# Expert outputs accumulated by indirect DMA straight into the residual rows in DRAM, with the final normalisation reworked to match

A Trainium2 kernel in raw Bass, reviewed for correctness before it was run.

## The reference

~~~python
import math
import jax
import jax.numpy as jnp
from jax import lax
import numpy as np
D_MODEL = 1024
BATCH = 1
SEQ = 1024
DEPTH = 1
CHUNK = 64
N_META = 16
D_MIX = D_MODEL
EPS = 1e-6
CONV_CH = D_MIX // 2
CONV_GROUPS = 8
CONV_K_MIX = 3
GDN_HEADS = 4
GDN_HEAD_DIM = 128
GDN_W = GDN_HEADS * GDN_HEAD_DIM
CONV_K_QKV = 4
GDN_CHUNK = CHUNK
PROJ_COLS = 3 * CONV_CH + 3 * GDN_W + GDN_W + 2 * GDN_HEADS
SPLIT_AT = [CONV_CH, 2 * CONV_CH, 3 * CONV_CH, 3 * CONV_CH + 3 * GDN_W,
            3 * CONV_CH + 4 * GDN_W, 3 * CONV_CH + 4 * GDN_W + GDN_HEADS]
N_GROUPS = 4
EXPERTS_PER_GROUP = 8
N_EXPERTS = N_GROUPS * EXPERTS_PER_GROUP
TOP_K = 2
D_EXPERT = D_MODEL // 2
EXPERT_BLOCK = 128
kernel_name = "hymba_conv_gdn_hmoe_layer"
def rms_norm(x, w):
    xf = x.astype(jnp.float32)
    y = xf * lax.rsqrt(jnp.mean(xf * xf, axis=-1, keepdims=True) + EPS)
    return (y * w.astype(jnp.float32)).astype(x.dtype)
def l2_normalize(x):
    xf = x.astype(jnp.float32)
    return xf * lax.rsqrt(jnp.sum(xf * xf, axis=-1, keepdims=True) + EPS)
def causal_depthwise_conv(x, w):
    K = w.shape[0]
    L = x.shape[1]
    xp = jnp.pad(x, ((0, 0), (K - 1, 0), (0, 0)))
    acc = xp[:, 0:L] * w[0]
    for j in range(1, K):
        acc = acc + xp[:, j:j + L] * w[j]
    return acc
def gated_delta_rule(q, k, v, g, beta):
    B, H, L, DK = q.shape
    DV = v.shape[-1]
    n_chunks = L // GDN_CHUNK
    def blocks(t):
        return t.reshape(B, H, n_chunks, GDN_CHUNK, *t.shape[3:])
    q, k, v, g, beta = (blocks(t) for t in (q * (DK ** -0.5), k, v, g, beta))
    g = jnp.cumsum(g, axis=-1)
    idx = jnp.arange(GDN_CHUNK)
    incl = idx[:, None] >= idx[None, :]
    strict = idx[:, None] > idx[None, :]
    decay = jnp.exp(jnp.where(incl, g[..., :, None] - g[..., None, :], -jnp.inf))
    kb = k * beta[..., None]
    lower = jnp.where(strict, jnp.einsum('bhnid,bhnjd->bhnij', kb, k) * decay, 0.0)
    eye = jnp.eye(GDN_CHUNK, dtype=q.dtype)
    rhs = jnp.concatenate([v * beta[..., None], kb * jnp.exp(g)[..., None]], axis=-1)
    sol = lax.linalg.triangular_solve(lower + eye, rhs, left_side=True, lower=True,
                                      unit_diagonal=True)
    u, w = sol[..., :DV], sol[..., DV:]
    intra = jnp.einsum('bhnid,bhnjd->bhnij', q, k) * decay
    g_last = g[..., -1]
    qg = q * jnp.exp(g)[..., None]
    kd = k * jnp.exp(g_last[..., None] - g)[..., None]
    a_last = jnp.exp(g_last)
    xs = tuple(jnp.moveaxis(t, 2, 0) for t in (qg, kd, u, w, intra, a_last))
    def step(S, inp):
        qg_c, kd_c, u_c, w_c, intra_c, a_c = inp
        v_new = u_c - jnp.einsum('bhik,bhkv->bhiv', w_c, S)
        o_c = (jnp.einsum('bhik,bhkv->bhiv', qg_c, S)
               + jnp.einsum('bhij,bhjv->bhiv', intra_c, v_new))
        S = S * a_c[..., None, None] + jnp.einsum('bhik,bhiv->bhkv', kd_c, v_new)
        return S, o_c
    S0 = jnp.zeros((B, H, DK, DV), q.dtype)
    _, o = lax.scan(step, S0, xs)
    return jnp.moveaxis(o, 0, 2).reshape(B, H, L, DV)
def hybrid_mixer(xn, w_in, conv_mix_w, conv_mix_norm_w, qkv_conv_w, a_log, dt_bias,
                 gdn_norm_w, w_out):
    B, L, _ = xn.shape
    proj = xn @ w_in
    gate_b, gate_c, u, qkv, z, a, b = jnp.split(proj, SPLIT_AT, axis=-1)
    y_a = gate_b * causal_depthwise_conv(gate_c * u, conv_mix_w)
    y_a = rms_norm(y_a.reshape(B, L, CONV_GROUPS, CONV_CH // CONV_GROUPS),
                   conv_mix_norm_w.reshape(CONV_GROUPS, CONV_CH // CONV_GROUPS))
    y_a = y_a.reshape(B, L, CONV_CH)
    qkv = jax.nn.silu(causal_depthwise_conv(qkv, qkv_conv_w))
    q, k, v = jnp.split(qkv, 3, axis=-1)
    q = l2_normalize(q.reshape(B, L, GDN_HEADS, GDN_HEAD_DIM))
    k = l2_normalize(k.reshape(B, L, GDN_HEADS, GDN_HEAD_DIM))
    v = v.reshape(B, L, GDN_HEADS, GDN_HEAD_DIM).astype(jnp.float32)
    beta = jax.nn.sigmoid(b.astype(jnp.float32))
    g = -jnp.exp(a_log.astype(jnp.float32)) * jax.nn.softplus(
        a.astype(jnp.float32) + dt_bias.astype(jnp.float32))
    pad = (-L) % GDN_CHUNK
    to_bhl = lambda t: jnp.pad(jnp.swapaxes(t, 1, 2),
                               [(0, 0), (0, 0), (0, pad)] + [(0, 0)] * (t.ndim - 3))
    o = gated_delta_rule(to_bhl(q), to_bhl(k), to_bhl(v), to_bhl(g), to_bhl(beta))
    o = jnp.swapaxes(o[:, :, :L], 1, 2).astype(xn.dtype)
    o = rms_norm(o, gdn_norm_w) * jax.nn.silu(z.reshape(B, L, GDN_HEADS, GDN_HEAD_DIM))
    y_b = o.reshape(B, L, GDN_W)
    return jnp.concatenate([y_a, y_b], axis=-1) @ w_out
def grouped_expert_ffn(xf, expert_idx, expert_w, w_gate, w_up, w_down):
    T, D = xf.shape
    n_assign = T * TOP_K
    n_blocks = (n_assign + N_EXPERTS * (EXPERT_BLOCK - 1) + EXPERT_BLOCK - 1) // EXPERT_BLOCK
    n_rows = n_blocks * EXPERT_BLOCK
    flat_e = expert_idx.reshape(-1).astype(jnp.int32)
    flat_w = expert_w.reshape(-1)
    flat_tok = jnp.arange(n_assign, dtype=jnp.int32) // TOP_K
    order = jnp.argsort(flat_e)
    sorted_e = flat_e[order]
    counts = jnp.bincount(flat_e, length=N_EXPERTS).astype(jnp.int32)
    padded = (counts + EXPERT_BLOCK - 1) // EXPERT_BLOCK * EXPERT_BLOCK
    pad_end = jnp.cumsum(padded)
    pad_start = pad_end - padded
    start = jnp.cumsum(counts) - counts
    dest = pad_start[sorted_e] + jnp.arange(n_assign, dtype=jnp.int32) - start[sorted_e]
    row_tok = jnp.full((n_rows,), T, jnp.int32).at[dest].set(flat_tok[order])
    row_w = jnp.zeros((n_rows,), xf.dtype).at[dest].set(flat_w[order].astype(xf.dtype))
    block_start = jnp.arange(n_blocks, dtype=jnp.int32) * EXPERT_BLOCK
    block_expert = jnp.minimum(jnp.searchsorted(pad_end, block_start, side='right'),
                               N_EXPERTS - 1).astype(jnp.int32)
    x_rows = jnp.concatenate([xf, jnp.zeros((1, D), xf.dtype)], axis=0)[row_tok]
    x_rows = x_rows.reshape(n_blocks, EXPERT_BLOCK, D)
    def expert_block(args):
        xb, e = args
        hid = jax.nn.silu(xb @ w_gate[e]) * (xb @ w_up[e])
        return hid @ w_down[e]
    y_rows = lax.map(expert_block, (x_rows, block_expert)).reshape(n_rows, D)
    out = jnp.zeros((T + 1, D), xf.dtype).at[row_tok].add(y_rows * row_w[:, None])
    return out[:T]
def hierarchical_moe(xn, w_group, b_group, w_router, b_router, w_gate, w_up, w_down):
    B, L, D = xn.shape
    xf = xn.reshape(-1, D)
    xr = xf.astype(jnp.float32)
    grp_prob = jax.nn.softmax(xr @ w_group.astype(jnp.float32) + b_group, axis=-1)
    p_grp, g_sel = lax.top_k(grp_prob, 1)
    exp_logits = jnp.einsum('td,dge->tge', xr, w_router.astype(jnp.float32)) + b_router
    exp_logits = jnp.take_along_axis(exp_logits, g_sel[:, :, None], axis=1)[:, 0]
    w_top, e_top = lax.top_k(jax.nn.softmax(exp_logits, axis=-1), TOP_K)
    w_top = w_top / jnp.sum(w_top, axis=-1, keepdims=True) * p_grp
    expert_idx = g_sel * EXPERTS_PER_GROUP + e_top
    y = grouped_expert_ffn(xf, expert_idx, w_top, w_gate, w_up, w_down)
    return y.reshape(B, L, D)
def setup_inputs(seed: int = 0) -> dict:
    key = jax.random.key(seed)
    ks = jax.random.split(key, 24)
    f32 = jnp.float32
    nrm = lambda k, shape, scale: jax.random.normal(k, shape, f32) * scale
    gain = lambda k, shape: 1.0 + 0.02 * jax.random.normal(k, shape, f32)
    dt = jnp.exp(jax.random.uniform(ks[8], (DEPTH, GDN_HEADS), f32,
                                    math.log(1e-3), math.log(1e-1)))
    dt_bias = dt + jnp.log(-jnp.expm1(-dt))
    a_log = jnp.log(jax.random.uniform(ks[7], (DEPTH, GDN_HEADS), f32, 1.0, 16.0))
    return {
        'x': jax.random.normal(ks[0], (BATCH, SEQ, D_MODEL), f32),
        'meta_tokens': nrm(ks[1], (N_META, D_MODEL), 1.0),
        'mix_norm_w': gain(ks[2], (DEPTH, D_MODEL)),
        'w_in': nrm(ks[3], (DEPTH, D_MODEL, PROJ_COLS), D_MODEL ** -0.5),
        'conv_mix_w': nrm(ks[4], (DEPTH, CONV_K_MIX, CONV_CH), CONV_K_MIX ** -0.5),
        'conv_mix_norm_w': gain(ks[5], (DEPTH, CONV_CH)),
        'qkv_conv_w': nrm(ks[6], (DEPTH, CONV_K_QKV, 3 * GDN_W), CONV_K_QKV ** -0.5),
        'a_log': a_log,
        'dt_bias': dt_bias,
        'gdn_norm_w': gain(ks[9], (DEPTH, GDN_HEAD_DIM)),
        'w_out': nrm(ks[10], (DEPTH, D_MIX, D_MODEL), D_MIX ** -0.5),
        'ffn_norm_w': gain(ks[11], (DEPTH, D_MODEL)),
        'w_group': nrm(ks[12], (DEPTH, D_MODEL, N_GROUPS), D_MODEL ** -0.5),
        'b_group': nrm(ks[13], (DEPTH, N_GROUPS), 0.01),
        'w_router': nrm(ks[14], (DEPTH, D_MODEL, N_GROUPS, EXPERTS_PER_GROUP), D_MODEL ** -0.5),
        'b_router': nrm(ks[15], (DEPTH, N_GROUPS, EXPERTS_PER_GROUP), 0.01),
        'w_gate': nrm(ks[16], (DEPTH, N_EXPERTS, D_MODEL, D_EXPERT), D_MODEL ** -0.5),
        'w_up': nrm(ks[17], (DEPTH, N_EXPERTS, D_MODEL, D_EXPERT), D_MODEL ** -0.5),
        'w_down': nrm(ks[18], (DEPTH, N_EXPERTS, D_EXPERT, D_MODEL), D_EXPERT ** -0.5),
        'final_norm_w': gain(ks[19], (D_MODEL,)),
    }
def reference(x, meta_tokens, mix_norm_w, w_in, conv_mix_w, conv_mix_norm_w, qkv_conv_w,
              a_log, dt_bias, gdn_norm_w, w_out, ffn_norm_w, w_group, b_group, w_router,
              b_router, w_gate, w_up, w_down, final_norm_w):
    B = x.shape[0]
    meta = jnp.broadcast_to(meta_tokens.astype(x.dtype)[None], (B, N_META, D_MODEL))
    h = jnp.concatenate([meta, x], axis=1)
    for layer in range(DEPTH):
        xn = rms_norm(h, mix_norm_w[layer])
        h = h + hybrid_mixer(xn, w_in[layer], conv_mix_w[layer], conv_mix_norm_w[layer],
                             qkv_conv_w[layer], a_log[layer], dt_bias[layer],
                             gdn_norm_w[layer], w_out[layer])
        xn = rms_norm(h, ffn_norm_w[layer])
        h = h + hierarchical_moe(xn, w_group[layer], b_group[layer], w_router[layer],
                                 b_router[layer], w_gate[layer], w_up[layer], w_down[layer])
    out = rms_norm(h, final_norm_w)
    return out[:, N_META:]
_drawn_inputs = setup_inputs
def setup_inputs(seed=0):
    import zlib
    import numpy as np
    out = dict(_drawn_inputs(seed))
    spreads = {}
    factors = {'conv_mix_norm_w': 8.118,
     'gdn_norm_w': 12.555,
     'b_group': 33.129,
     'b_router': 25.236,
     'final_norm_w': 8.064,
     'ffn_norm_w': 4.712}
    for name, (base, spread) in spreads.items():
        noise = np.random.default_rng([zlib.crc32(name.encode()), seed]).standard_normal(out[name].shape)
        drawn = base * np.exp(spread * noise) if base else spread * noise
        out[name] = jnp.asarray(drawn.astype(out[name].dtype))
    for name, factor in factors.items():
        out[name] = (out[name] * factor).astype(out[name].dtype)
    return out
~~~

## The kernel before

This version passed the check below.

Parts that the change does not touch are left out, as marked.

~~~python
from contextlib import ExitStack
import numpy as np
import concourse.bass as bass
from concourse import mybir
F32 = mybir.dt.float32
I32 = mybir.dt.int32
F32R = mybir.dt.float32r
ALU = mybir.AluOpType
ACT = mybir.ActivationFunctionType
AX_X = mybir.AxisListType.X
D = 1024
META = 16
L = META + 1024
KD = D // 128
C = 104
NC = L // C
NB = NC // 2
H = 4
KINDS = 7
Z, GC, UU, GB, Q, K, V = range(KINDS)
PIECE = [(0, 348), (348, 346), (694, 346)]
LEVELS = 7
GROUPS = [range(0, 4), range(4, 8), range(8, 10)]
E = 32
NG = 4
EPG = E // NG
CAP = 128
OVER = (2 * L - 1) // CAP
BLOCKS = E + OVER
MAXQ = -(-L // CAP) - 1
BIG = 4096
FE = 512
GRP_DIFF, TOP_DIFF, RANK_IN, TABLE_IN = 6, 27, 51, 101
EPS = 1e-6
STOP = None
WU = 4096
NCOL = 28 * 1024
CONST = {}
_at = 0
for _n, _w in [("ident", 128), ("eps", 1), ("ob", 1), ("sel", 8), ("ones", 128), ("bones", 128), ("incl", C),
               ("strict", C), ("lev", LEVELS * C), ("iota", 128), ("tok", NC), ("dst", 2 * NC), ("r4", NG), ("r8", EPG)]:
    CONST[_n] = (_at, _w)
    _at += _w
NCONST = _at
NFIRST = CONST["ones"][0]
PAR = {}
# ... lines 47 to 51 left out
NPAR = _at
def constants():
    a = np.zeros((128, NCONST), np.float32)
    def put(name, v):
        o, w = CONST[name]
        a[: v.shape[0], o:o + w] = v
    i = np.arange(128)
    c = np.arange(C)
    put("ident", np.eye(128))
    put("ones", np.ones((128, 128)))
    put("bones", (i[:, None] // 64 == i[None, :] // 64) * 1.0)
    put("incl", (c[None, :] >= c[:, None]) * 1.0)
    put("strict", (c[None, :] > c[:, None]) * 1.0)
    lev = []
    for n in range(LEVELS):
        s = 1 << n
        r, q = c[:, None], c[None, :]
        pairs = (r // (2 * s) == q // (2 * s)) & ((r // s) % 2 == 1) & ((q // s) % 2 == 0)
        lev.append(pairs.T if n else pairs)
    put("lev", np.concatenate(lev, 1) * 1.0)
    put("iota", np.broadcast_to(i[None, :], (128, 128)))
    tok = i[:C, None] + C * np.arange(NC)[None, :]
    put("tok", tok - BIG)
    put("dst", (2 * tok[:, :, None] + np.arange(2)[None, None, :] - BIG).reshape(C, 2 * NC))
    put("r4", np.broadcast_to(8 - np.arange(NG)[None, :], (128, NG)))
    put("r8", np.broadcast_to(16 - np.arange(EPG)[None, :], (128, EPG)))
    put("eps", np.full((128, 1), EPS))
    put("sel", np.concatenate([np.eye(8)] * 2, 0))
    put("ob", np.full((128, 1), 128 * EPS * EPS))
    return a
def layer_kernel(nc, x, consts, par, mix_w, wt, w_out, ffn_w, fin_w, w_gate, w_up, w_down, out, stop=None):
    ctx = ExitStack()
    with ctx:
        NF = 52952
        arena = ctx.enter_context(nc.sbuf_tensor("arena", [128, NF], F32))
        bank = [ctx.enter_context(nc.psum_tensor(f"bank{i}", [128, 512], F32)) for i in range(8)]
        h_dram = nc.dram_tensor("h_rows", (L, D), F32, kind="Internal").ap()
        xn_dram = nc.dram_tensor("xn_rows", (L, D), F32, kind="Internal").ap()
        y_dram = nc.dram_tensor("y_rows", (2 * L, D), F32, kind="Internal").ap()
        arena_base = nc.sbuf_base - 4 * NF
        def place(name, at, *dims, dtype=F32R):
            n = int(np.prod(dims))
            a = nc.alloc_sbuf_tensor_at(name, [128, n], dtype, offset=arena_base + 4 * at)[:, :]
            return a.rearrange("p (a b) -> p a b", a=dims[0]) if len(dims) == 2 else a
        def sem(name):
            return ctx.enter_context(nc.semaphore(name))
        class Zone:
            def __init__(self, at, end):
                self.at, self.end = at, end
            def take(self, *dims):
                n = int(np.prod(dims))
                a = arena[:, self.at:self.at + n]
                self.at += n
                assert self.at <= self.end, (self.at, self.end)
                if len(dims) == 2:
                    a = a.rearrange("p (a b) -> p a b", a=dims[0])
                if len(dims) == 3:
                    a = a.rearrange("p (a b c) -> p a b c", a=dims[0], b=dims[1])
                return a
        KEEP = 3024
# ... lines 112 to 114 left out
        GBASE = zx.end
# ... lines 116 to 139 left out
        small = keep.take(4, 40)
        stat = keep.take(2, 4)
        ea = keep.take(H)
        zl = Zone(CONST["lev"][0], CONST["lev"][0] + CONST["lev"][1])
# ... lines 144 to 179 left out
        NX = 7
# ... lines 181 to 191 left out
        PAIRS = GBASE + 2 * WU
# ... lines 193 to 233 left out
        xr_loaded = [sem("xr_loaded0"), sem("xr_loaded1")]
        h_stored, x2_stored = sem("h_stored"), sem("x2_stored")
        ff_stat, ffr_done, tr_done, x2T_done = sem("ff_stat"), sem("ffr_done"), sem("tr_done"), sem("x2T_done")
        lg_ps, lg_done = sem("logits_in_psum"), sem("logits_done")
# ... lines 238 to 256 left out
        ze = Zone(zy.end - 8320 + WU, zx.end - D)
        fw = arena[:, zx.end - D:zx.end]
        gs = [ze.take(FE), ze.take(FE)]
        hid = ze.take(FE)
        ysb = [ze.take(D), ze.take(D)]
        def pair(name, *dims):
            n = int(np.prod(dims))
            ze.at += 2 * n
            assert ze.at <= ze.end
            return (place(name + "_hi", ze.at - 2 * n, *dims), place(name + "_lo", ze.at - n, *dims))
        xgT = [pair(f"xgT{p}", KD, 128) for p in range(2)]
        hidT = pair("hidT", 4, 128)
        xg = [ze.take(D), ze.take(D)]
        gi = [ze.take(1).bitcast(I32) for _ in range(2)]
        si = [ze.take(1).bitcast(I32) for _ in range(2)]
        wcol = [ze.take(1) for _ in range(2)]
        r_dve, r_act, r_pe, tables = sem("route_dve"), sem("route_act"), sem("route_pe"), sem("tables_done")
        xg_zero, icol, gathered, scattered = sem("xg_zero"), sem("icol_done"), [sem("gathered0"), sem("gathered1")], [sem("scattered0"), sem("scattered1")]
        xt_e, xte_act, xte_dve = sem("xt_experts"), sem("xte_act"), sem("xte_dve")
        g_done, u_done, silu_e, hid_done = sem("gate_done"), sem("up_done"), sem("silu_e"), sem("hid_done")
        ht_e, hta_done, hte_done, d_done, y_act = (sem("ht_experts"), sem("hta_done"), sem("hte_done"), sem("down_done"),
                                                     sem("y_act"))
        moe_done, gi2_done = sem("moe_done"), sem("gi2_done")
        fw_loaded = sem("fw_loaded")
        f_sum, f_add, f_stat, f_rstd, f_out = sem("f_sum"), sem("f_add"), sem("f_stat"), sem("f_rstd"), sem("f_out")
        f_stored = sem("f_stored")
        FT = (L - META) // 128
        hf_loaded, yf_loaded = [[sem(f"{n}_loaded{t}") for t in range(FT)] for n in ("hf", "yf")]
        hf = [wraw[t // 4][:, t % 4 * D:(t % 4 + 1) * D] for t in range(FT)]
        zf = Zone(GBASE + 2 * WU, NF)
        yf = [zf.take(2 * D) for _ in range(FT)]
        of = [zf.take(D) for _ in range(FT)]
        UNIT_SRC = [w_gate, w_up, w_down]
        def load_unit(eng, e, slot):
            src = UNIT_SRC[slot]
            s = src[e] if isinstance(e, int) else src[bass.ds(e, 1)].rearrange("o p n -> (o p) n")
            eng.dma_start(wraw[slot], s).then_inc(w_sem[slot], 16)
        def over_loop(eng, body):
            total = eng.value_load(over_i[0:1, OVER:OVER + 1], min_val=0, max_val=OVER)
            with eng.Fori(0, OVER) as j:
                with eng.If(j < total):
                    body(j)
        def tail_sync(sp):
            sp.wait_ge(oy_done, H)
            sp.dma_start(ffw, ffn_w).then_inc(s_ffw, 16)
            for u in range(2):
                sp.dma_start(h_sb[u][0:C, :], x[u * C:(u + 1) * C, :]).then_inc(xr_loaded[u], 16)
            def store(i, u, t):
                rows = slice(t * C, (t + 1) * C) if isinstance(t, int) else bass.ds(t * C, C)
                sp.wait_ge(res_done, (t + 1) * 2)
                sp.dma_start(h_dram[rows, :], h_sb[u][0:C, :]).then_inc(h_stored, 16)
                sp.wait_ge(x2_done, t + 1)
                sp.dma_start(xn_dram[rows, :], x2_sb[u][0:C, :]).then_inc(x2_stored, 16)
                sp.wait_ge(h_stored, (t + 1) * 16)
                sp.wait_ge(x2_stored, (t + 1) * 16)
            with sp.Fori(0, NC // 2 - 1) as i:
                for u in range(2):
                    store(i, u, i * 2 + u)
                    sp.dma_start(h_sb[u][0:C, :], x[bass.ds((i * 2 + u + 2) * C, C), :]).then_inc(xr_loaded[u], 16)
            for u in range(2):
                store(None, u, NC - 2 + u)
            sp.wait_ge(tables, 1)
            load_unit(sp, 0, 2)
            sp.dma_start(fw, fin_w).then_inc(fw_loaded, 16)
            if stop == "route":
                sp.wait_ge(fw_loaded, 16)
                for m in range(3):
                    sp.wait_ge(w_sem[m], 16)
                return
            def refill(b, m, e):
                sp.wait_ge(hi_done[m], b * 2)
                sp.wait_ge(lo_done[m], b * 2)
                load_unit(sp, e, m)
            refill(1, 0, 1)
            with sp.Fori(1, E - 1) as e:
                refill(e, 1, e)
                refill(e + 1, 0, e + 1)
                refill(e, 2, e)
            for m in (1, 2):
                refill(E - 1, m, E - 1)
            def over(j):
                ex = sp.value_load(over_i[0:1, bass.ds(j, 1)], min_val=0, max_val=E - 1)
                for m in range(3):
                    refill(j + E, m, ex)
            over_loop(sp, over)
            total = sp.value_load(over_i[0:1, OVER:OVER + 1], min_val=0, max_val=OVER)
            for t in range(FT):
                if t % 4 == 0:
                    sp.wait_ge(lo_done[t // 4], (total + E) * 2)
                sp.dma_start(hf[t], h_dram[META + t * 128:META + (t + 1) * 128, :]).then_inc(hf_loaded[t], 16)
            sp.wait_ge(moe_done, 1)
            y_v = y_dram.rearrange("(t k) d -> t (k d)", k=2)
            for t in range(FT):
                sp.dma_start(yf[t], y_v[META + t * 128:META + (t + 1) * 128, :]).then_inc(yf_loaded[t], 16)
            for t in range(FT):
                sp.wait_ge(f_out, t + 1)
                sp.dma_start(out[t * 128:(t + 1) * 128, :], of[t]).then_inc(f_stored, 16)
            sp.wait_ge(f_stored, 16 * FT)
        def tail_tensor(pe):
            def out_tile(u, b, k):
                o, cols = bank[2 * u + b][0:C, :], slice(b * 512, (b + 1) * 512)
                nc.tensor.matmul(o, y_hi[u][:, k, :], w_out_hi[:, k, cols], start=(k == 0), stop=False)
                nc.tensor.matmul(o, y_hi[u][:, k, :], w_out_lo[:, k, cols], start=False, stop=False)
                m = nc.tensor.matmul(o, y_lo[u][:, k, :], w_out_hi[:, k, cols], start=False, stop=(k == KD - 1))
                if k == KD - 1:
                    m.then_inc(out_done, 1)
            def out_half(t, u, b):
                if b == 0:
                    pe.wait_ge(yst_done, t + 1)
                for k in range(KD):
                    out_tile(u, b, k)
            def turn_rows(t, u):
                pe.wait_ge(x2_done, t + 1)
                for b in range(2):
                    for k in range(4):
# ... lines 372 to 399 left out
            flat = lambda a: a[0:C].rearrange("p t e -> p (t e)")
            nc.tensor.matmul(bank[0][0:C, 0:NC * E], strict, flat(ecnt), start=True, stop=False)
            nc.tensor.matmul(bank[0][0:C, 0:NC * E], ones[0:C, 0:C], flat(epre), start=False, stop=True)
            nc.tensor.matmul(bank[1][:, 0:E], ones[0:C, :], tcnt[0:C], start=True, stop=True).then_inc(r_pe, 1)
            pe.wait_ge(r_dve, TABLE_IN)
# ... lines 405 to 417 left out
            def product(out, hi_lo, k, m, cols, start, stop_):
                kk = KD if m < 2 else 4
                wh, wl = [w[m].rearrange("p (k n) -> p k n", k=kk)[:, k, cols] for w in (w_hi, w_lo)]
                xh, xl = [x[:, k, :] for x in hi_lo]
                nc.tensor.matmul(out, xh, wh, start=start, stop=False)
                nc.tensor.matmul(out, xh, wl, start=False, stop=False)
                return nc.tensor.matmul(out, xl, wh, start=False, stop=stop_)
            def gate_up(e, p, m, tiles):
                for k in tiles:
# ... lines 427 to 474 left out
        def tail_scalar(act):
# ... lines 476 to 478 left out
            def y_high(u, t):
                cols = slice(t * C, (t + 1) * C) if isinstance(t, int) else bass.ds(t * C, C)
                nc.scalar.activation(y_hi[u], yT[:, :, cols], ACT.Copy).then_inc(y_hi_done, 1)
            y_high(0, 0)
# ... lines 483 to 487 left out
            def chunk_ff(u, t, more):
# ... lines 489 to 492 left out
                nc.scalar.activation(x2_sb[u][0:C, :], h_sb[u][0:C, :], ACT.Square,
                                     accum_out=stat[0:C, u, 0:1]).then_inc(ff_stat, 1)
                act.wait_ge(ff_stat, t * 2 + 1)
                nc.scalar.activation(stat[0:C, u, 1:2], stat[0:C, u, 0:1], ACT.Ln, scale=1.0 / D,
                                     bias=eps[0:C, :]).then_inc(ff_stat, 1)
                act.wait_ge(ff_stat, t * 2 + 2)
                nc.scalar.activation(stat[0:C, u, 2:3], stat[0:C, u, 1:2], ACT.Exp, scale=-0.5).then_inc(ffr_done, 1)
                for b in range(2):
                    act.wait_ge(tr_done, t * 2 + b + 1)
# ... lines 502 to 507 left out
            for u in range(2):
                chunk_ff(u, NC - 2 + u, False)
            def split(e, m):
                act.wait_ge(w_sem[m], e * 16 + 16)
# ... lines 512 to 519 left out
            nc.scalar.activation(tk[4][0:C], tk[4][0:C], ACT.Exp).then_inc(r_act, 1)
            act.wait_ge(h_stored, 16 * NC)
            act.wait_ge(x2_stored, 16 * NC)
            split(0, 0)
# ... lines 524 to 537 left out
            def y_out(e, p):
                act.wait_ge(d_done, e + 1)
                act.wait_ge(icol, e + 2)
                for b in range(2):
                    m = nc.scalar.activation(ysb[p][:, b * 512:(b + 1) * 512], bank[3 + b][:, :], ACT.Copy, scale=wcol[p])
                m.then_inc(y_act, 1)
            turned(0, 0)
# ... lines 545 to 556 left out
            with act.Fori(0, E // 2 - 1) as j:
                expert(j * 2 + 1, 1)
                expert(j * 2 + 2, 0)
            split(E - 1, 1)
            down_in(E - 2)
            silu_gate(E - 1, 1)
            y_out(E - 2, 0)
            split(E - 1, 2)
            down_in(E - 1)
            y_out(E - 1, 1)
            def over(j):
                for m in range(3):
                    split(j + E, m)
                turned(j + E, 0)
                silu_gate(j + E, 0)
                down_in(j + E)
                y_out(j + E, 0)
            over_loop(act, over)
            nc.scalar.preload_act_table_set("natural_log_exp_and_others")
            for t in range(FT):
                u = t % 2
                act.wait_ge(f_add, t + 1)
                nc.scalar.activation(of[t], hf[t], ACT.Square, accum_out=stat[:, u, 0:1]).then_inc(f_stat, 1)
                act.wait_ge(f_stat, 2 * t + 1)
                nc.scalar.activation(stat[:, u, 1:2], stat[:, u, 0:1], ACT.Ln, scale=1.0 / D, bias=eps).then_inc(f_stat, 1)
                act.wait_ge(f_stat, 2 * t + 2)
                nc.scalar.activation(stat[:, u, 2:3], stat[:, u, 1:2], ACT.Exp, scale=-0.5).then_inc(f_rstd, 1)
        def tail_vector(dve):
            def logits_of(t, u):
                dve.wait_ge(lg_ps, t + 1)
                o = logits[0:C, t, :] if isinstance(t, int) else logits[0:C, bass.ds(t, 1), :].rearrange("p o n -> p (o n)")
                nc.vector.tensor_tensor(o, bank[6 + u][0:C, 0:36], param("bias", C), ALU.add).then_inc(lg_done, 1)
            for q in range(4):
                dve.wait_ge(wo_hi_done, q + 1)
                nc.vector.tensor_tensor(w_out_lo[:, 2 * q:2 * q + 2, :], w_out_raw[:, 2 * q:2 * q + 2, :],
                                        w_out_hi[:, 2 * q:2 * q + 2, :].bitcast(F32), ALU.subtract).then_inc(wo_lo_done, 1)
            dve.wait_ge(s_ffw, 16)
            def residual(t, u, loads):
                dve.wait_ge(xr_loaded[u], loads)
                for b in range(2):
                    dve.wait_ge(out_done, t * 2 + b + 1)
                    hs = h_sb[u][0:C, b * 512:(b + 1) * 512]
                    nc.vector.tensor_tensor(hs, bank[2 * u + b][0:C, :], hs, ALU.add).then_inc(res_done, 1)
                dve.wait_ge(ffr_done, t + 1)
                nc.vector.scalar_tensor_tensor(x2_sb[u][0:C, :], h_sb[u][0:C, :], stat[0:C, u, 2:3], ffw[0:C, :],
                                               ALU.mult, ALU.mult).then_inc(x2_done, 1)
            residual(0, 0, 16)
            with dve.Fori(0, NC // 2 - 1) as i:
# ... lines 605 to 638 left out
            T = [a[0:C] for a in tk]
            G = [a[0:C] for a in grp_v]
            X = [a[0:C] for a in exp_v]
# ... lines 642 to 648 left out
            for g in range(NG):
                step(tt(prod[:, :, g, :], le[:, :, g, :], per(G[0][:, :, g], EPG), ALU.mult), wait=g == NG - 1)
            step(tt(X[0], prod[:, :, 0, :], prod[:, :, 1, :], ALU.add), wait=False)
            step(tt(X[1], prod[:, :, 2, :], prod[:, :, 3, :], ALU.add))
            step(tt(X[0], X[0], X[1], ALU.add))
# ... lines 654 to 664 left out
            for k in range(2):
                v = e1h[k][0:C].rearrange("p t (g e) -> p t g e", g=NG)
                for g in range(NG):
                    step(tt(v[:, :, g, :], X[1 + 2 * k], per(G[0][:, :, g], EPG), ALU.mult), wait=k == 1 and g == NG - 1)
            step(tt(ecnt[0:C], e1h[0][0:C], e1h[1][0:C], ALU.add), wait=False)
            step(nc.vector.memset(epre[0:C, 0, :], 0.0))
            for t in range(1, NC):
# ... lines 672 to 692 left out
            for k in range(2):
                for dst, v in ((rk, rank_ps), (ex, ei), (ob, obb)):
                    step(tt(e3[0:C], v, e1h[k][0:C], ALU.mult))
                    step(red(dst[:, :, k], e3[0:C], ALU.add))
            F = [tk2[n][0:C] for n in range(8)]
            step(ts(F[4], F[1], float(CAP), None, ALU.is_ge))
# ... lines 699 to 706 left out
            step(tt(F[6], F[6], F[2], ALU.add))
            step(tt(slot1h[0:C], const("iota", C).unsqueeze(1).to_broadcast([C, 2 * NC, 128]), per(F[5], 128), ALU.is_equal), wait=False)
            step(tt(blk1h[0:C], const("iota", C)[:, 0:BLOCKS].unsqueeze(1).to_broadcast([C, 2 * NC, BLOCKS]),
                    per(F[6], BLOCKS), ALU.is_equal))
            tok = const("tok", C)
            for k in range(2):
                kk = slice(k, 2 * NC, 2)
                step(tt(vals[0:C, kk, 0, :], blk1h[0:C, kk, :], per(tok, BLOCKS), ALU.mult), wait=False)
            step(tt(vals[0:C, :, 1, :], blk1h[0:C], per(const("dst", C), BLOCKS), ALU.mult), wait=False)
            n = step(tt(vals[0:C, :, 2, :], blk1h[0:C], per(F[0], BLOCKS), ALU.mult))
            assert n == TABLE_IN, (n, "TABLE_IN")
            split(0, 0)
            dve.wait_ge(r_pe, 2)
            tab = bank[2][:, 0:3 * BLOCKS].rearrange("p (a b) -> p a b", a=3)
            step(ts(ttab.rearrange("p b a -> p a b"), tab[:, 0:2, :], float(BIG), None, ALU.add))
            step(nc.vector.tensor_copy(itab, ttab))
            nc.vector.tensor_copy(wtab, tab[:, 2, :]).then_inc(tables, 1)
# ... lines 724 to 726 left out
            def columns(eg, pg, es, ps):
                if eg is not None:
                    nc.vector.tensor_copy(gi[pg], itab[:, eg, 0:1] if isinstance(eg, int) else
                                          itab[:, bass.ds(eg, 1), 0:1].rearrange("p o n -> p (o n)"))
                if es is not None:
                    b = slice(es, es + 1) if isinstance(es, int) else bass.ds(es, 1)
                    nc.vector.tensor_copy(si[ps], itab[:, b, 1:2].rearrange("p o n -> p (o n)"))
                    m = nc.vector.tensor_copy(wcol[ps], wtab[:, b])
                    m.then_inc(icol, 1)
# ... lines 736 to 759 left out
            def expert(e, p, before):
# ... lines 761 to 765 left out
                if before is not None:
                    dve.wait_ge(scattered[p], before * 16)
                columns(e + 3, 1 - p, e, p)
                split(e, 2)
# ... lines 770 to 772 left out
                expert(j * 2, 0, j)
                expert(j * 2 + 1, 1, j)
            expert(E - 2, 0, E // 2 - 1)
            split(E - 1, 1)
            down_in(E - 2)
            split(E - 1, 2)
            dve.wait_ge(scattered[1], (E // 2 - 1) * 16)
            columns(None, None, E - 1, 1)
            hidden(E - 1, 1)
            down_in(E - 1)
            def over(j):
                dve.wait_ge(scattered[0], (j + E // 2) * 16)
                dve.wait_ge(scattered[1], E // 2 * 16)
                columns(j + E, 0, j + E, 0)
                for m in range(3):
                    split(j + E, m)
                turned(j + E, 0)
                hidden(j + E, 0)
                down_in(j + E)
            over_loop(dve, over)
            dve.wait_ge(fw_loaded, 16)
            for t in range(FT + 1):
                if t < FT:
                    dve.wait_ge(hf_loaded[t], 16)
                    dve.wait_ge(yf_loaded[t], 16)
                    nc.vector.tensor_tensor(hf[t], hf[t], yf[t][:, 0:D], ALU.add).then_inc(f_sum, 1)
                    dve.wait_ge(f_sum, t + 1)
                    nc.vector.tensor_tensor(hf[t], hf[t], yf[t][:, D:2 * D], ALU.add).then_inc(f_add, 1)
                if t:
                    rstd = stat[:, (t - 1) % 2, 2:3]
                    dve.wait_ge(f_rstd, t)
                    nc.vector.scalar_tensor_tensor(of[t - 1], hf[t - 1], rstd, fw, ALU.mult, ALU.mult).then_inc(f_out, 1)
        def tail_pool(pool):
            last_row, last_choice = pool.to_reg(L - 1), pool.to_reg(2 * L - 1)
            pool.wait_ge(oy_done, H)
            def y_low(t, u):
                cols = slice(t * C, (t + 1) * C) if isinstance(t, int) else bass.ds(t * C, C)
                pool.wait_ge(y_hi_done, t + 1)
                nc.gpsimd.tensor_tensor(y_lo[u], yT[:, :, cols], y_hi[u].bitcast(F32), ALU.subtract).then_inc(yst_done, 1)
            y_low(0, 0)
            y_low(1, 1)
            with pool.Fori(0, NC // 2 - 1) as i:
                for u in range(2):
                    pool.wait_ge(out_done, i * 4 + 2 * u + 2)
                    y_low(i * 2 + u + 2, u)
            if stop == "route":
                return
            def gather(p):
                nc.gpsimd.indirect_dma_start(out=xg[p], out_offset=None, in_=xn_dram,
                                             in_offset=bass.IndirectOffsetOnAxis(ap=gi[p], axis=0),
                                             bounds_check=last_row, oob_is_err=False).then_inc(gathered[p], 16)
            def scatter(e, p):
                pool.wait_ge(icol, e + 2)
                pool.wait_ge(y_act, e + 1)
                nc.gpsimd.indirect_dma_start(out=y_dram, out_offset=bass.IndirectOffsetOnAxis(ap=si[p], axis=0),
                                             in_=ysb[p], in_offset=None,
                                             bounds_check=last_choice, oob_is_err=False).then_inc(scattered[p], 16)
            pool.wait_ge(out_done, 2 * NC)
            for p in range(2):
                nc.gpsimd.memset(xg[p], 0.0).then_inc(xg_zero, 1)
            pool.wait_ge(xg_zero, 2)
            pool.wait_ge(x2_stored, 16 * NC)
            pool.wait_ge(icol, 1)
            gather(0)
            gather(1)
            pool.wait_ge(gi2_done, 1)
            pool.wait_ge(xte_act, 1)
            gather(0)
            for e in range(E):
                if e + 3 < E:
                    pool.wait_ge(icol, e + 2)
                    gather((e + 3) % 2)
                scatter(e, e % 2)
            for p in range(2):
                pool.wait_ge(scattered[p], E // 2 * 16)
            total = pool.value_load(over_i[0:1, OVER:OVER + 1], min_val=0, max_val=OVER)
            for j in range(OVER):
                with pool.If(total > j):
                    pool.wait_ge(icol, j + E + 2)
                    gather(0)
                    scatter(j + E, 0)
                    pool.wait_ge(scattered[0], (j + E // 2 + 1) * 16)
            nc.gpsimd.memset(stat[0:1, 0, 3:4], 0.0).then_inc(moe_done, 1)
        block = ctx.enter_context(nc.Block())
        def tile_done(h, kind, pieces=3):
            return h * 21 + 9 + 3 * kind + pieces
        SLOT = {Z: 0, GC: 1, UU: 2, GB: 0, Q: 1, K: 2, V: 1}
        def use(h, kind):
            return {Z: h * 2 + 2, GB: h * 2 + 3, GC: h * 3 + 2, Q: h * 3 + 3, V: h * 3 + 4,
                    UU: h * 2 + 2, K: h * 2 + 3}[kind]
        ACT_ORDER = [Z, GC, Q, K, V]
        CONV0 = 36
        def by_act(h, kind, pieces=3):
            return h * 15 + 9 + 3 * ACT_ORDER.index(kind) + pieces
        def by_dve(h, kind, pieces=3):
            return h * 6 + 3 * (kind - UU) + pieces
        ROUNDS = ["ktr", "grow", "vtr", "gk", "gq", "mtr", "ttr0"]
        for n in range(1, LEVELS):
            ROUNDS += [f"z{n}", f"rz{n}"] + ([f"ttr{n}"] if n < LEVELS - 1 else [])
        ACT_R = [r for r in ROUNDS if r in ("ktr", "grow") or r.startswith("ttr")]
        DVE_R = [r for r in ROUNDS if r == "grow" or r not in ACT_R]
        def at(order, h, name, g):
            return h * (3 * len(order)) + 3 * order.index(name) + g + 1
        SUMS = ["mix", "o"]
        SUM_BANK = [6, 7, 2]
# ... lines 878 to 887 left out
        def _(sp):
# ... lines 889 to 892 left out
            def load_p(s, n):
                src = (wt[n].rearrange("p (k n) -> p k n", k=KD) if isinstance(n, int) else
                       wt[bass.ds(n, 1)].rearrange("o p (k n) -> (o p) k n", k=KD))
                sp.dma_start(p_raw[s], src).then_inc(p_loaded[s], 16)
            for t in range(4):
# ... lines 898 to 907 left out
            load_p(0, 3 + Z)
            def head_loads(h, after, kind, at_head):
                sp.wait_ge(proj_done, tile_done(h, after))
                load_p(SLOT[kind], (h + at_head) * 7 + 3 + kind)
            with sp.Fori(0, H - 1) as h:
                head_loads(h, Z, GB, 0)
# ... lines 914 to 926 left out
        def project(pe, out, pc, slot, tiles=range(KD)):
            o, n = PIECE[pc]
            for k in tiles:
                hi, lo = xn_hi[:, k, o:o + n], xn_lo[:, k, o:o + n]
                nc.tensor.matmul(out[:, 0:n], p_hi[slot][:, k, :], hi, start=(k == 0), stop=False)
                nc.tensor.matmul(out[:, 0:n], p_hi[slot][:, k, :], lo, start=False, stop=False)
                m = nc.tensor.matmul(out[:, 0:n], p_lo[slot][:, k, :], hi, start=False, stop=(k == KD - 1))
            if k == KD - 1:
                m.then_inc(proj_done, 1)
# ... lines 936 to 939 left out
        def _(pe):
# ... lines 941 to 964 left out
            for pc, (o, n) in enumerate(PIECE):
                for k in range(KD):
                    for i, part in enumerate((xn_hi, xn_lo)):
                        m = nc.tensor.matmul(bank[3 + pc][0:16, 0:n], wab_hl[:, k, :], part[:, k, o:o + n],
                                             start=(k == 0 and i == 0), stop=(k == KD - 1 and i == 1))
                m.then_inc(ab_done, 1)
            def gate_rows():
# ... lines 972 to 976 left out
            def gate_sums():
# ... lines 978 to 980 left out
                nc.tensor.matmul(bank[6][:, 64:104], ones[0:C, :], gf, start=True, stop=True).then_inc(gsum_done, 1)
            def fill(h, kind, pc, tiles=range(KD)):
                s = SLOT[kind]
                if tiles[0] > 0:
                    project(pe, bank[pc], pc, s, tiles)
                    return
                if pc == 0:
                    pe.wait_ge(p_lo_done[s], use(h, kind))
                if kind == Z:
                    pe.wait_ge(proj_act, h * 15 + 6 + pc + 1)
                elif kind in (GC, UU):
                    pe.wait_ge(proj_act, by_act(h, kind - 1, pc + 1))
                elif kind in (GB, Q):
                    pe.wait_ge(proj_dve, by_dve(h, kind - 1, pc + 1))
                else:
                    pe.wait_ge(proj_act, by_act(h, kind - 1, pc + 1))
                project(pe, bank[pc], pc, s, tiles)
            def rnd(h, name):
# ... lines 999 to 1038 left out
            def scan(h, last):
# ... lines 1040 to 1044 left out
                for c in range(NC):
                    o = bank[(5, 7)[c % 2]][:, 0:C]
                    pe.wait_ge(s_done, h * (NC + 1) + c + 1)
                    nc.tensor.matmul(bank[3][0:C, 0:128], chunk(kT, c), state, start=True, stop=True).then_inc(ks_done, 1)
                    if not last and c < 9:
                        fill(h, Q + c // 3, c % 3, range(0, 3))
                    if c >= 2:
                        pe.wait_ge(osq_done, h * NC + c - 1)
                    nc.tensor.matmul(o, state, chunk(qg, c), start=True, stop=False)
                    pe.wait_ge(r_done, h * NC + c + 1)
                    nc.tensor.matmul(bank[4][0:C, 0:128], rT[0:C, c, :], r_sb[0:C, :],
                                     start=True, stop=True).then_inc(vnp_done, 1)
                    if not last and c < 9:
                        fill(h, Q + c // 3, c % 3, range(3, 5))
                    pe.wait_ge(vn_done, h * NC + c + 1)
                    nc.tensor.matmul(o, vn_sb[0:C, :], dTi[0:C, c, :], start=False, stop=True)
                    nc.tensor.matmul(bank[6][:, 0:128], kd[0:C, c, :], vn_sb[0:C, :],
                                     start=True, stop=True).then_inc(ods_done, 1)
                    if not last and c < 9:
                        fill(h, Q + c // 3, c % 3, range(5, 8))
            def scan_end(h):
# ... lines 1066 to 1110 left out
            with pe.Fori(0, H - 1) as h:
                mixer(h, False)
            mixer(H - 1, True)
            if stop == "mixer":
# ... lines 1115 to 1117 left out
        def _(act):
# ... lines 1119 to 1167 left out
            for n in range(5, 9):
                first_piece(n)
            def silu(dst, n):
                nc.scalar.activation(dst, cv[n], ACT.Silu).then_inc(silu_done, 1)
            def log_exp_tables():
                nc.scalar.preload_act_table_set("natural_log_exp_and_others")
# ... lines 1174 to 1191 left out
            ob = const("ob")
            for s, dst in enumerate((cv[0], kT, cv[2])):
                act.wait_ge(conv_step, 28 + 4 * s)
                silu(dst, s)
# ... lines 1196 to 1214 left out
            k_norm(0)
            def grp(h, name, dst):
                for g in range(3):
                    act.wait_ge(gdn_done, at(ROUNDS, h, name, g))
                    nc.scalar.activation(dst[0:C, gsl(g), :], bmat(g)[0:C], ACT.Copy).then_inc(gdn_act, 1)
            def mixer(h, last):
                for g in range(3):
# ... lines 1222 to 1524 left out
        def _(pool):
# ... lines 1526 to 1532 left out
            def mixer(h, last):
# ... lines 1534 to 1539 left out
                pool.wait_ge(silu_done, h * 3 + 1)
                nc.gpsimd.tensor_tensor(qg, cv[0], qg, ALU.mult).then_inc(qg_done, 1)
                pool.wait_ge(proj_dve, by_dve(h, GB))
                nc.gpsimd.tensor_tensor(sq[0], cv[0], cv[0], ALU.mult).then_inc(sq_done, 1)
                if not last:
                    pool.wait_ge(gdn_done, at(ROUNDS, h, f"z{LEVELS - 1}", 2))
                    g_incl(h + 1)
                for c in range(NC):
                    pool.wait_ge(osq_done, h * NC + c + 1)
                    nc.gpsimd.tensor_tensor(chunk(sq[1], c), chunk(sq[1], c), osq[c % 2], ALU.add).then_inc(osum_done, 1)
            with pool.Fori(0, H - 1) as h:
                mixer(h, False)
# ... lines 1552 to 1555 left out
def kernel(**inputs):
# ... lines 1557 to 1564 left out
    par = np.zeros((128, NPAR), np.float32)
    def put(name, v):
        o, w = PAR[name]
        par[:, o:o + w] = v
# ... lines 1569 to 1595 left out
    for name, v in ins.items():
        v = np.ascontiguousarray(v)
        arrays["in_" + name] = v
        aps.append(nc.dram_tensor("in_" + name, v.shape, F32, kind="ExternalInput").ap())
    out = nc.dram_tensor("out_y", (L - META, D), F32, kind="ExternalOutput").ap()
# ... lines 1601 to 1604 left out
~~~

## The change

The expert outputs used to be scattered into a separate DRAM array with two rows per token, which the final stage reloaded and added on VectorE. This version scatters each expert block with an accumulating indirect DMA directly into `h_rows`, so those rows already hold the residual plus both expert outputs when they are loaded. Successive scatters are chained on their completion semaphores so that two read-modify-writes of one row never overlap. The final stage then needs one load per tile, ScalarE statistics started directly from that load, and a single VectorE multiply.

~~~diff
--- before.py
+++ after.py
@@ -71,9 +71,9 @@
     put("lev", np.concatenate(lev, 1) * 1.0)
     put("iota", np.broadcast_to(i[None, :], (128, 128)))
     tok = i[:C, None] + C * np.arange(NC)[None, :]
     put("tok", tok - BIG)
-    put("dst", (2 * tok[:, :, None] + np.arange(2)[None, None, :] - BIG).reshape(C, 2 * NC))
+    put("dst", np.repeat(tok - BIG, 2, axis=1))
     put("r4", np.broadcast_to(8 - np.arange(NG)[None, :], (128, NG)))
     put("r8", np.broadcast_to(16 - np.arange(EPG)[None, :], (128, EPG)))
     put("eps", np.full((128, 1), EPS))
     put("sel", np.concatenate([np.eye(8)] * 2, 0))
@@ -86,9 +86,8 @@
         arena = ctx.enter_context(nc.sbuf_tensor("arena", [128, NF], F32))
         bank = [ctx.enter_context(nc.psum_tensor(f"bank{i}", [128, 512], F32)) for i in range(8)]
         h_dram = nc.dram_tensor("h_rows", (L, D), F32, kind="Internal").ap()
         xn_dram = nc.dram_tensor("xn_rows", (L, D), F32, kind="Internal").ap()
-        y_dram = nc.dram_tensor("y_rows", (2 * L, D), F32, kind="Internal").ap()
         arena_base = nc.sbuf_base - 4 * NF
         def place(name, at, *dims, dtype=F32R):
             n = int(np.prod(dims))
             a = nc.alloc_sbuf_tensor_at(name, [128, n], dtype, offset=arena_base + 4 * at)[:, :]
@@ -277,15 +276,14 @@
         ht_e, hta_done, hte_done, d_done, y_act = (sem("ht_experts"), sem("hta_done"), sem("hte_done"), sem("down_done"),
                                                      sem("y_act"))
         moe_done, gi2_done = sem("moe_done"), sem("gi2_done")
         fw_loaded = sem("fw_loaded")
-        f_sum, f_add, f_stat, f_rstd, f_out = sem("f_sum"), sem("f_add"), sem("f_stat"), sem("f_rstd"), sem("f_out")
+        f_stat, f_rstd, f_out = sem("f_stat"), sem("f_rstd"), sem("f_out")
         f_stored = sem("f_stored")
         FT = (L - META) // 128
-        hf_loaded, yf_loaded = [[sem(f"{n}_loaded{t}") for t in range(FT)] for n in ("hf", "yf")]
+        hf_loaded = [sem(f"hf_loaded{t}") for t in range(FT)]
         hf = [wraw[t // 4][:, t % 4 * D:(t % 4 + 1) * D] for t in range(FT)]
         zf = Zone(GBASE + 2 * WU, NF)
-        yf = [zf.take(2 * D) for _ in range(FT)]
         of = [zf.take(D) for _ in range(FT)]
         UNIT_SRC = [w_gate, w_up, w_down]
         def load_unit(eng, e, slot):
             src = UNIT_SRC[slot]
@@ -339,16 +337,13 @@
                 for m in range(3):
                     refill(j + E, m, ex)
             over_loop(sp, over)
             total = sp.value_load(over_i[0:1, OVER:OVER + 1], min_val=0, max_val=OVER)
+            sp.wait_ge(moe_done, 1)
             for t in range(FT):
                 if t % 4 == 0:
                     sp.wait_ge(lo_done[t // 4], (total + E) * 2)
                 sp.dma_start(hf[t], h_dram[META + t * 128:META + (t + 1) * 128, :]).then_inc(hf_loaded[t], 16)
-            sp.wait_ge(moe_done, 1)
-            y_v = y_dram.rearrange("(t k) d -> t (k d)", k=2)
-            for t in range(FT):
-                sp.dma_start(yf[t], y_v[META + t * 128:META + (t + 1) * 128, :]).then_inc(yf_loaded[t], 16)
             for t in range(FT):
                 sp.wait_ge(f_out, t + 1)
                 sp.dma_start(out[t * 128:(t + 1) * 128, :], of[t]).then_inc(f_stored, 16)
             sp.wait_ge(f_stored, 16 * FT)
@@ -574,13 +569,15 @@
             over_loop(act, over)
             nc.scalar.preload_act_table_set("natural_log_exp_and_others")
             for t in range(FT):
                 u = t % 2
-                act.wait_ge(f_add, t + 1)
+                act.wait_ge(hf_loaded[t], 16)
                 nc.scalar.activation(of[t], hf[t], ACT.Square, accum_out=stat[:, u, 0:1]).then_inc(f_stat, 1)
                 act.wait_ge(f_stat, 2 * t + 1)
                 nc.scalar.activation(stat[:, u, 1:2], stat[:, u, 0:1], ACT.Ln, scale=1.0 / D, bias=eps).then_inc(f_stat, 1)
                 act.wait_ge(f_stat, 2 * t + 2)
+                if t >= 2:
+                    act.wait_ge(f_out, t - 1)
                 nc.scalar.activation(stat[:, u, 2:3], stat[:, u, 1:2], ACT.Exp, scale=-0.5).then_inc(f_rstd, 1)
         def tail_vector(dve):
             def logits_of(t, u):
                 dve.wait_ge(lg_ps, t + 1)
@@ -790,21 +787,13 @@
                 hidden(j + E, 0)
                 down_in(j + E)
             over_loop(dve, over)
             dve.wait_ge(fw_loaded, 16)
-            for t in range(FT + 1):
-                if t < FT:
-                    dve.wait_ge(hf_loaded[t], 16)
-                    dve.wait_ge(yf_loaded[t], 16)
-                    nc.vector.tensor_tensor(hf[t], hf[t], yf[t][:, 0:D], ALU.add).then_inc(f_sum, 1)
-                    dve.wait_ge(f_sum, t + 1)
-                    nc.vector.tensor_tensor(hf[t], hf[t], yf[t][:, D:2 * D], ALU.add).then_inc(f_add, 1)
-                if t:
-                    rstd = stat[:, (t - 1) % 2, 2:3]
-                    dve.wait_ge(f_rstd, t)
-                    nc.vector.scalar_tensor_tensor(of[t - 1], hf[t - 1], rstd, fw, ALU.mult, ALU.mult).then_inc(f_out, 1)
+            for t in range(FT):
+                dve.wait_ge(f_rstd, t + 1)
+                nc.vector.scalar_tensor_tensor(of[t], hf[t], stat[:, t % 2, 2:3], fw, ALU.mult, ALU.mult).then_inc(f_out, 1)
         def tail_pool(pool):
-            last_row, last_choice = pool.to_reg(L - 1), pool.to_reg(2 * L - 1)
+            last_row = pool.to_reg(L - 1)
             pool.wait_ge(oy_done, H)
             def y_low(t, u):
                 cols = slice(t * C, (t + 1) * C) if isinstance(t, int) else bass.ds(t * C, C)
                 pool.wait_ge(y_hi_done, t + 1)
@@ -823,16 +812,19 @@
                                              bounds_check=last_row, oob_is_err=False).then_inc(gathered[p], 16)
             def scatter(e, p):
                 pool.wait_ge(icol, e + 2)
                 pool.wait_ge(y_act, e + 1)
-                nc.gpsimd.indirect_dma_start(out=y_dram, out_offset=bass.IndirectOffsetOnAxis(ap=si[p], axis=0),
-                                             in_=ysb[p], in_offset=None,
-                                             bounds_check=last_choice, oob_is_err=False).then_inc(scattered[p], 16)
+                if e and e < E:
+                    pool.wait_ge(scattered[1 - p], (e + 1) // 2 * 16)
+                nc.gpsimd.indirect_dma_start(out=h_dram, out_offset=bass.IndirectOffsetOnAxis(ap=si[p], axis=0),
+                                             in_=ysb[p], in_offset=None, bounds_check=last_row, oob_is_err=False,
+                                             compute_op=ALU.add).then_inc(scattered[p], 16)
             pool.wait_ge(out_done, 2 * NC)
             for p in range(2):
                 nc.gpsimd.memset(xg[p], 0.0).then_inc(xg_zero, 1)
             pool.wait_ge(xg_zero, 2)
             pool.wait_ge(x2_stored, 16 * NC)
+            pool.wait_ge(h_stored, 16 * NC)
             pool.wait_ge(icol, 1)
             gather(0)
             gather(1)
             pool.wait_ge(gi2_done, 1)
~~~

## The check

The check is the build for the chip, then a run in the instruction-level simulator with its race detector on. The run must end, and the outputs must be finite and agree with the reference within bounds. The ways it can end:

A. it passes
B. a data race: two accesses to the same memory (SBUF, PSUM or DRAM) that nothing orders, a PSUM bank conflict among them
C. a semaphore race: a wait that different increments can meet, or an increment or clear that is not ordered with a wait and can change what the wait sees
D. deadlock or hang: instructions wait on each other for ever, whether the build finds the cycle, the simulator stops, or the run times out
E. NaN or inf turns up in an output or on the way
F. wrong values: finite, but they differ from the reference by more than the check allows
G. a read of memory that was never written or still holds another tile's data, or an access out of bounds
H. the build refuses the kernel: no space, an operand or instruction that the hardware rules do not allow, or a check of the builder such as low-precision accumulation
I. the chip stops the program with an error

## The review, before the run

**Accumulating scatters against each other (highest risk).** A token's two experts sit in different blocks, so two DMAs add into one `h_dram` row and must not overlap.
- `scatter` now has `pool.wait_ge(scattered[1 - p], (e + 1) // 2 * 16)`. For e=1 it needs `scattered[0]` at 16, for e=2 `scattered[1]` at 16, for e=3 `scattered[0]` at 32, for e=31 `scattered[0]` at 256.
- Each value is the total of all opposite-parity scatters issued so far, so no partial mix of increments can meet it. Scatter e-2 was covered by the wait before scatter e-1 on the same queue.
- Overflow blocks skip that wait. Both parities are drained first by `pool.wait_ge(scattered[p], E // 2 * 16)`, and each overflow trip waits for its own scatter.
- The wait is always on a DMA already issued, so it adds no cycle.

**Duplicate rows inside one DMA.** The Trainium skill's DMA page says a repeated destination loses all but one addend. A block holds one expert's tokens, and a token's two experts differ, so real rows are distinct. Empty slots hold 4096, above `last_row` = 1039, and are dropped by the bounds check, as the gather's indices already are.

**Index table.** `np.repeat(tok - BIG, 2, axis=1)` gives column 2t+k, the order that `kk = slice(k, 2 * NC, 2)` uses. Its values equal those already carried for the gather, so table precision is no worse.

**Initial rows.** SP's stores of h must land before the first accumulate. `pool.wait_ge(h_stored, 16 * NC)` needs 160, and ten stores each give 16. Nothing SP needs for those stores lies after this Pool wait.

**Final loads.** `sp.wait_ge(moe_done, 1)` now precedes every `hf` load. The memset that raises it follows all scatter waits, including taken overflow trips. The `lo_done` waits still protect `wraw[0]` and `wraw[1]`.

**Moved `of`.** With `yf` gone, `of` starts at `GBASE + 2 * WU`, the same base as `PAIRS`, so it probably overlays expert weight pairs. ScalarE writes `of[t]` only after `hf_loaded[t]`. That follows `moe_done`, the scatters, `y_act` and `d_done`, so PE has finished with those weights. The zone is smaller than before.

**Final pipeline.**
- ScalarE waits for `hf_loaded[t]`. VectorE reads `hf[t]` after `f_rstd`, so it inherits that order.
- `stat[:, u, 2:3]` is reused at t+2. `act.wait_ge(f_out, t - 1)` proves that VectorE finished tile t-2. At t=2 it needs 1, which depends on Exp 0 and on the earlier `fw_loaded`, not on any later ScalarE step, so there is no deadlock.
- `stat[:, u, 1:2]`: Ln at t overwrites what Exp at t-2 read. Square t's `f_stat` increment, awaited before Ln, comes later in the same in-order queue. The passing version relies on that too, in `columns`, where only the last copy increments `icol`.
- `stat` column 0 is covered by the earlier `f_stat` wait.
- `of[t]` is written by Square and then by VectorE, ordered by `f_rstd`. SP stores it after `f_out`.

**Other buffers.** `ysb[p]`, `si[p]` and `wcol[p]` keep their protection through `scattered[p]` and `icol`. No shown reference to `y_dram`, `yf`, `f_sum`, `f_add` or `last_choice` remains.

**Numerics.** The sum is still h plus two fp32 addends, possibly in another order.

**Operand rules.** The accumulate is issued from GpSimd, as the Trainium skill's DMA page requires, with fp32 on both sides and no cast.

The place that deserves the least trust is the indirect call itself: `compute_op=ALU.add` together with a register bounds check and skipped rows. The earlier version exercised the bounds check with a plain copy only. No rule shown forbids the combination.

A 86%, B 4%, C 1%, D 1%, E 1%, F 3%, G 1%, H 3%, I 0%

Forecast: A

## The result

The version passed the check. It also gave the right result on a Trainium2 chip.

## Which parts matter

Each of these was run through the same check:

- the change without its part at lines 90 to 287 (from `y_dram = nc.dram_tensor("y_rows", (2 * L, D), F32, kind="Internal").ap`) of the kernel before: passed the check

## Why

**Two accumulates into one row.** An accumulating DMA reads its destination and writes it later, and another write landing in between is lost; the Trainium skill's DMA page states this. A token's two expert blocks both add into the same row of `h_dram`, so scatters that share a token must not overlap.

The new line `pool.wait_ge(scattered[1 - p], (e + 1) // 2 * 16)` ensures that for the main loop. At e=1 it asks for 16 on `scattered[0]`, at e=2 for 16 on `scattered[1]`, at e=3 for 32, at e=31 for 256. Each is the full count of the opposite-parity scatters issued so far, so no partial mix meets it. Without the line, `y_act` and `icol` would let the next scatter start with the previous one in flight, and an addend could be lost (not run).

**The guard on that wait.** Overflow trips always use p=0, so `scattered[1]` stops at 256. Without `e < E`, the trip with e=33 would ask for 34 // 2 * 16 = 272, which never arrives: a hang whenever a second overflow block is taken (not run). With the guard, overflow scatters are ordered by the drain after the main loop and by `pool.wait_ge(scattered[0], (j + E // 2 + 1) * 16)`.

**Rows and bounds.** `np.repeat(tok - BIG, 2, axis=1)` gives both choices of a token the same row, in the order that `kk = slice(k, 2 * NC, 2)` uses. Empty slots keep index 4096, above `last_row` = 1039. Keeping the old table with its 2·token+choice values while switching to `last_row` would hit wrong rows and drop others (not run).

**Base rows before the first add.** Pool waits for `h_stored` at 160, which is ten stores of 16. The code holds a second path: ScalarE passes `act.wait_ge(h_stored, 16 * NC)` before `split(0, 0)`, and every scatter waits for a later `y_act`. By the code, the new Pool wait therefore repeats an order that already existed.

**Sums before the final load.** The old code loaded `hf` before `moe_done`, because h rows no longer changed by then. Now they do, and `sp.wait_ge(moe_done, 1)` stands ahead of the loads. The memset that raises it follows every scatter wait. Left in its old place, the load could read rows without their expert outputs (not run).

**The statistics slot.** `stat[:, u, 2:3]` is reused every second tile. Formerly `f_add` covered this through VectorE's queue order, since add t came after the multiply of tile t-2. With the adds gone, `act.wait_ge(f_out, t - 1)` takes that role. Without it, Exp at t could overwrite the value that the multiply of t-2 still reads (not run).

**Placement.** The run without the part at lines 90 to 287 kept `y_dram`, `yf`, the unused semaphores and the old position of `of`, and it passed. Removing them and moving `of` down is cleanup; correctness does not depend on it.

**Not settled.** No run removed a single wait, so the need for each wait rests on reading the code. Nothing shown says whether the check's inputs fill any overflow block.

## On a chip

The version also gave the right result on a Trainium2 chip, so `compute_op=ALU.add` with a register bounds check and skipped rows worked there for that run's data. One right run does not show that every ordering holds under other timings, nor that the overflow path was exercised.

## The review in hindsight

The forecast was right. The deciding step was working `(e + 1) // 2 * 16` out at e=1, 2, 3 and 31 and matching each value to the scatters already issued, then adding that scatter e-2 was covered by the wait before e-1. The check of the moved `moe_done` wait and of `f_out` at t=2 closed two other new dependencies.

Its least-trusted place, the accumulating indirect call with a register bounds check, was a fair choice because no line shown could prove it. The simulator and the chip both accepted it.

Two points were thinner than they could be. On the overflow blocks it said that they skip the wait and why that is safe, but not that the skip is required: 272 on `scattered[1]` could never be met. On the base rows it credited only Pool's `h_stored` wait, although ScalarE's earlier wait on the same semaphore, through `y_act`, already orders the stores before any scatter. Neither changes the verdict.

## What to carry to other kernels

When separate output rows are replaced by an accumulating DMA into a shared array, check that each accumulate waits for the full count of the one before, that the base data lands first, and that every later read moves behind the last accumulate. Compute the wait values over every trip, tail blocks included, because a formula for alternating semaphores can ask for a count that the tail never produces. When an engine's step is removed, look for reuse that its queue order was protecting, and find the wait that replaces it.
